# Gated linear-attention block with adaptive norms and a convolutional feed-forward

A Trainium2 kernel in Tile, and a series of changes to it. Each change is traced through the code, then its result is given.

The kernel plans its work as a list `steps`; each entry names the weights it takes and a function `mm` that issues its matmuls, while `side` and `halfway` attach other work to a step. A weight is loaded into a `big` buffer and split into a hi and a lo part in a `wsp` pair (four slots for each of the tags `whi` and `wlo`), so that each product becomes three PE passes that accumulate in a PSUM bank. Weights that `steps` needs again are stored split to DRAM through the list `wstores`; later uses load those parts with `w_load_one`, which consults the host-side table `live` before it takes a `wsp` or `big` pair. The opening steps and the `"own"` steps run under `tc.manual_schedule` for all five engines; in the others Activation and SP keep the written order, and the rest is ordered by data dependencies and by the release of slots.

## The inputs

The reference program's inputs, by name, type and shape:

~~~text
x: float32 [1, 2048, 1024]
c: float32 [1, 1024]
ln1_g: float32 [1, 1024]
ln2_g: float32 [1, 1024]
w_ada: float32 [1, 1024, 6144]
b_ada: float32 [1, 6144]
w_in: float32 [1, 1024, 3600]
lb_params: float32 [1, 512]
w_gk: float32 [1, 16, 256]
b_gk: float32 [1, 256]
gn_a: float32 [1, 128]
gn_b: float32 [1, 128]
w_out: float32 [1, 1024, 1024]
w_up: float32 [1, 1024, 5632]
conv_w: float32 [1, 3, 5632]
conv_b: float32 [1, 5632]
w_down: float32 [1, 2816, 1024]
lnf_g: float32 [1024]
~~~

## The kernel

This version passes the check below. Parts that the changes do not touch are left out, as marked.

~~~python
from collections import defaultdict
from contextlib import ExitStack
import concourse.bass as bass
import concourse.tile as tile
from concourse import mybir
from concourse.masks import make_identity
from concourse._compat import with_exitstack
F32 = mybir.dt.float32
F32R = mybir.dt.float32r
U8 = mybir.dt.uint8
AF = mybir.ActivationFunctionType
ALU = mybir.AluOpType
AX = mybir.AxisListType
ENG = mybir.EngineType
P = 128
S = 2048
D = 1024
KD = D // P
DFF = 2816
NF = DFF // P
T = 512
NT = T // P
NSUB = S // T
CH = 64
HC = CH // 2
RK = 16
GW = T + RK
LEAD = 96
WBUF = 1152
BBUF = 1088
EPS = 1e-6
TINY = 2.0 ** -63
SET_SIGMOID, SET_LNEXP, SET_SILU = 2, 6, 18
FILL = 5
DOWN_ORDER = list(range(FILL, NF)) + list(range(FILL))
DOWN_PAIRS = (6, 5)
DOWN_AT = (0, 6)
W_LOAD, W_PREP = 4, 2
# ... lines 39 to 77 left out
):
    nc = tc.nc
    act, vec, pool, pe, sp = nc.scalar, nc.vector, nc.gpsimd, nc.tensor, nc.sync
    WIDX = {n: i for i, n in enumerate(weight_names())}
    lead = ctx.enter_context(tc.tile_pool(name="lead", bufs=1))
    slots = ctx.enter_context(tc.tile_pool(name="slots", bufs=61))
    wsp = ctx.enter_context(tc.tile_pool(name="wsp", bufs=4))
    bigp = ctx.enter_context(tc.tile_pool(name="bigp", bufs=12))
    dram = ctx.enter_context(tc.tile_pool(name="dram", bufs=1, space=bass.MemoryType.DRAM))
    const = ctx.enter_context(tc.tile_pool(name="const", bufs=1))
    small = ctx.enter_context(tc.tile_pool(name="small", bufs=3))
    psp = ctx.enter_context(tc.tile_pool(name="psp", bufs=8, space=bass.MemoryType.PSUM))
# ... lines 90 to 92 left out
    def slot(dt=F32):
        return slots.tile([P, T], dt, tag="s", name="s")
    def big(dt=F32):
        return bigp.tile([P, BBUF], dt, tag="big", name="big")
    def bank():
        return psp.tile([P, T], F32, tag="ps", name="ps")
    def tiny(n, tag):
        return small.tile([P, n], F32, tag=tag, name=tag)
# ... lines 101 to 114 left out
    def cons(shape, name, dt=F32):
        return const.tile(shape, dt, name=name)
    lead.tile([P, LEAD], F32, name="lead")
# ... lines 118 to 133 left out
    maskf = slots.tile([P, P], F32, tag="s", name="maskf")
# ... lines 135 to 148 left out
    pool.affine_select(
# ... lines 150 to 152 left out
        fill=0.0,
        base=0,
        pattern=[[1, P]],
        channel_multiplier=-1,
# ... lines 157 to 161 left out
    def load_rest():
# ... lines 163 to 166 left out
        sp.dma_start(gk_raw, wgk)
        act.copy(wgk_sb, gk_raw)
        lo = slice(2 * RK, 3 * RK)
        vec.tensor_tensor(wgk_sb[lo], gk_raw[lo], wgk_sb[lo].bitcast(F32), op=ALU.subtract)
        sp.dma_start(bgk_sb, bgk)
        sp.dma_start(gna_sb, gna)
        sp.dma_start(gnb_sb, gnb)
        sp.dma_start(cw_sb.rearrange("p a b -> p (a b)"), cw)
        sp.dma_start(cb_sb, cb)
        sp.dma_start(lnf_sb, lnf)
        mx, e_, sm = tiny(4, "lba"), tiny(4, "lbb"), tiny(4, "lbc")
        vec.tensor_tensor(mx, lb_sb, lb_sb, op=ALU.max)
        vec.tensor_tensor(mx, lb_sb, mx, op=ALU.subtract)
        act.activation(e_, mx, AF.Exp)
        vec.reciprocal(sm, e_)
        vec.tensor_tensor(sm, e_, sm, op=ALU.mult)
        vec.tensor_tensor(lb_sb, sm, sm, op=ALU.subtract)
        vec.tensor_scalar(omlb, lb_sb, -1.0, 1.0, op0=ALU.mult, op1=ALU.add)
    ada_acc = {}
    def ada_start(j):
        ada_acc[j] = []
        for hh in range(2):
            acc = slot()
            pool.memset(acc, 0.0)
            sp.dma_start(acc[0:1, :], b_ada[j - 2 : j - 1, hh * T : (hh + 1) * T])
            ada_acc[j].append(acc)
    ada_raw = {}
    def ada_load(j, k):
        ada_raw[j, k] = []
        for hh in range(2):
            raw = slot()
            sp.dma_start(raw, w_ada[k * P : (k + 1) * P, (j - 2) * D + hh * T : (j - 2) * D + (hh + 1) * T])
            ada_raw[j, k].append(raw)
    def ada_tile(j, k):
        for acc, raw in zip(ada_acc[j], ada_raw.pop((j, k))):
            vec.scalar_tensor_tensor(acc, raw, c_sb[:, k : k + 1], acc, op0=ALU.mult, op1=ALU.add)
    def ada_columns(j, ks):
        acc = ada_acc[j]
        pt = bank()
        for k in ks:
            pe.matmul(
                pt[:, k : k + 1], lhsT=acc[k // 4][:, (k % 4) * P : (k % 4 + 1) * P], rhs=ones[:, 0:1], start=True, stop=True
            )
        return pt[:, ks[0] : ks[-1] + 1], slice(ks[0], ks[-1] + 1)
    def ada_norm2(j, ks):
        pt, kc = ada_columns(j, ks)
        if j == 4:
            vec.scalar_tensor_tensor(gain[1][:, kc], pt, 1.0, g2_sb[:, kc], op0=ALU.add, op1=ALU.mult)
        else:
            vec.tensor_copy({2: gt[0], 3: shift2, 5: gt[1]}[j][:, kc], pt)
    ada1_raw = {}
    def ada1_load(k):
        ada1_raw[k] = []
        for n in range(4):
            raw = slot()
            sp.dma_start(raw, w_ada1[k, n])
            ada1_raw[k].append(raw)
# ... lines 224 to 257 left out
    def ada1_end(k):
# ... lines 259 to 270 left out
        )
    def rstd_start(parts, n):
        v = tiny(n, f"rv{n}")
        r = tiny(n, f"rr{n}")
# ... lines 275 to 278 left out
    def rstd_end(v, r, n):
# ... lines 280 to 284 left out
        return r
    def square_mean(src, dst, n):
        junk = slot()
        act.activation(junk[:, 0 : src.shape[-1]], src, AF.Square, scale=float(n) ** -0.5, accum_out=dst)
# ... lines 289 to 291 left out
    last_use = {}
    def add(names, mm, kind="early", last=0):
        steps.append((names, mm, kind))
        n0 = sum(len(st[0]) for st in steps[:-1])
        for n in range(len(names)):
            last_use[n0 + n] = len(steps) - 1 + (last[n] if isinstance(last, tuple) else last)
        return len(steps) - 1
    def at(i, fn):
        side[i].append(fn)
    halfway = defaultdict(list)
    due = []
    def at_half(i, fn):
        halfway[i].append(fn)
    def run_half():
        while due:
            due.pop(0)()
    def split_passes(a, b):
        return ((a[0], b[0]), (a[0], b[1]), (a[1], b[0]))
    def feature_mm(h, dst):
        def mm(w):
            pt = bank()
            n = 0
            for k in range(KD):
                if k == KD // 2:
                    run_half()
                for wv, hv in split_passes(w[0], h[k]):
                    pe.matmul(
                        pt, lhsT=wv[:, k * P : (k + 1) * P], rhs=hv, start=(n == 0), stop=(n == 3 * KD - 1)
                    )
                    n += 1
            dst.append(pt)
        return mm
    def token_mm(lhs, i, n, banks):
        def mm(w):
            if i == 0:
                banks.extend(bank() for _ in range(NT))
            for tt in range(NT):
                for k2 in range(2):
                    k = 2 * i + k2
                    ps = split_passes(lhs[k], w[0])
                    for m, (hv, wv) in enumerate(ps):
                        pe.matmul(
                            banks[tt],
                            lhsT=hv[:, tt * P : (tt + 1) * P],
                            rhs=wv[:, k2 * T : (k2 + 1) * T],
                            start=(i == 0 and k2 == 0 and m == 0),
                            stop=(i == n - 1 and k2 == 1 and m == 2),
                        )
        return mm
    def norm_T(xn, sg, dst, k):
        norm_end(norm_turn(xn, k), sg, dst, k, vec)
    def norm_turn(xn, k):
# ... lines 344 to 347 left out
        return pt
    def norm_end(pt, sg, dst, k, hi_engine, between=None):
        hf = slot()
        shift = m1_sb[:, k, 1:2] if sg == 0 else shift2[:, k : k + 1]
# ... lines 352 to 377 left out
    def norm1_rstd(s):
        return rstd_end(*rstd_start(n1.pop(s), 4), 4)
# ... lines 380 to 397 left out
    def row_parts(acc):
# ... lines 399 to 401 left out
        return hi, lo
    def rstd_row(parts):
        n_ = parts[0].shape[-1]
        pt = bank()[:, 0:n_]
# ... lines 406 to 422 left out
    def norm1_parts(s):
        nacc[s] = row_parts(nacc[s])
    def norm1_stats(s):
        rrow[s] = rstd_row(nacc.pop(s))
# ... lines 427 to 441 left out
    x1_d = [[dram.tile([P, D], F32, name=f"x1d{s}_{k}") for k in range(4)] for s in range(NSUB)]
    acts_d = [[dram.tile([P, D], F32, name=f"actd{i}_{f}") for f in range(NF)] for i in range(2)]
    T_d = [[[dram.tile([P, T], F32, name=f"td{i}_{t}_{p}") for p in range(NF // 2)] for t in range(4)] for i in range(2)]
    h12_d = [[dram.tile([P, T], F32, name=f"h12d{i}_{k}") for k in range(4)] for i in range(2)]
    def x1_of(s, j):
        return x1[s][j % 4][:, (j // 4) * T : (j // 4 + 1) * T]
    def resid_load(s):
        x1[s] = []
        for k in range(4):
            t_ = big()
            for half in range(2):
                k0 = (k + 4 * half) * P
                sp.dma_start(t_[:, half * T : (half + 1) * T], xt_d[k0 : k0 + P, s * T : (s + 1) * T])
            x1[s].append(t_)
# ... lines 456 to 464 left out
    def norm2_T(s, ks):
        for k in ks:
            h1T.setdefault(s, {})[k] = parts_of(norm2_f32(s, k))
    def c3(t_, n=CH):
        return t_.rearrange("p (c t) -> p c t", t=n)
    class Unit:
        def __init__(self, sc, qscale, st, heads):
            self.sc, self.qscale, self.st, self.heads = sc, qscale, st, heads
# ... lines 473 to 522 left out
        def stage_c(self):
# ... lines 524 to 533 left out
            for n, hd in enumerate(self.heads):
# ... lines 535 to 537 left out
                if not last:
                    pool.memset(qp[hd["hi"] :], 0.0)
                o4 = qp.rearrange("p (n two t) -> p n two t", two=2, t=CH)
                self.qmul(o4[rs, :, 0], q4[rs, :, 0], b4[rs, :, 0])
                pool.tensor_tensor(
                    o4[rs, :, 1],
                    self.qx[rs],
                    dv[rs, :, 0:1].broadcast_to([hd["hi"] - hd["lo"], NT, CH]),
                    op=ALU.mult,
                )
                self.qp.append(qp)
                if last and hd["lo"]:
                    pool.memset(qp[: hd["lo"]], 0.0)
            self.kt = slot()
            act.copy(self.kt, pt)
            self.q = None
            self.e4 = None
# ... lines 555 to 557 left out
        def scores(self, hd):
            kt_t, qt_t = self.e2, self.e1
            lo, hi, v, col = hd["lo"], hd["hi"], hd["v"], hd["col"]
            sb = bank()
            for p in range(NT):
                for r0 in range(0, P, HC):
                    c0, c1 = p * P + r0, p * P + (r0 // CH + 1) * CH
                    pe.matmul(
                        sb[r0 : r0 + HC, c0:c1],
                        lhsT=kt_t[lo:hi, c0 : c0 + HC],
                        rhs=qt_t[lo:hi, c0:c1],
                        start=True,
                        stop=True,
                        tile_position=(lo, r0),
                    )
                pe.matmul(
                    sb[0:CH, p * P + CH : (p + 1) * P],
                    lhsT=self.kx[lo:hi, p, :],
                    rhs=self.qx[lo:hi, p, :],
                    start=True,
                    stop=True,
                )
            sct = slot().rearrange("p (n t) -> p n t", t=P)
            pool.memset(sct, 0.0)
            sv = sb.rearrange("p (n t) -> p n t", t=P)
            for c0 in range(0, P, HC):
                rs = slice(c0, c0 + HC)
                mk = mask[rs, c0:P].unsqueeze(1).broadcast_to([HC, NT, P - c0])
                vec.copy_predicated(sct[rs, :, c0:P], mk, sv[rs, :, c0:P])
            self.sct.append(sct)
        def stage_d2(self):
            for hd in self.heads[1:]:
                self.scores(hd)
            ub = bank()
            for p in range(NT):
                for hd in self.heads:
                    lo, hi, v, col = hd["lo"], hd["hi"], hd["v"], hd["col"]
                    pe.matmul(
                        ub[lo:hi, p * P : (p + 1) * P],
                        lhsT=self.kt[:, p * P + lo : p * P + hi],
                        rhs=v[p][:, col : col + P],
                        start=True,
                        stop=True,
                    )
            self.sp = slots.tile([P, NT - 1, P], F32, tag="s", name="sprev")
            prev = St[self.st]
            for p in range(NT - 1):
                vec.scalar_tensor_tensor(
                    self.sp[:, p], prev, self.dp[:, p : p + 1], ub[:, p * P : (p + 1) * P], op0=ALU.mult, op1=ALU.add
                )
                prev = self.sp[:, p]
            self.ub = ub
            self.kt = self.kx = self.qx = None
            self.e1 = self.e2 = None
        def stage_e(self):
# ... lines 613 to 680 left out
    def plan_A(s, hurry):
# ... lines 682 to 710 left out
        if first:
            targets = [pf[0], pf[1], pf[2], pf[3], pkb[0], pkb[1]]
            def start_mm(k):
                def mm(w):
                    if k == 0:
                        for t_ in targets:
                            t_.append(bank())
                    for j, t_ in enumerate(targets):
                        if j == (2 if k == 0 else 1):
                            mid(k)
                        for m, (wv, hv) in enumerate(split_passes(w[0], h[k])):
                            pe.matmul(
                                t_[0],
                                lhsT=wv[:, j * P : (j + 1) * P],
                                rhs=hv,
                                start=(k == 0 and m == 0),
                                stop=(k == KD - 1 and m == 2),
                            )
# ... lines 729 to 731 left out
            for hd in range(4):
                tick[f"f{hd}"] = i
        else:
            for hd in range(4):
                tick[f"f{hd}"] = add([f"f{hd}"], feature_mm(h, pf[hd]))
        def section(name, banks, src=h):
            w4 = []
            wide = name == "ga"
            stride = GW if wide else T
            cuts = [(0, T // 2), (T // 2, GW)] if wide else [(0, T)]
            def token(tt):
                def mm(w):
                    w4.extend(w)
                    pts = [bank() for _ in cuts]
                    m = 0
                    for kp in range(4):
                        if kp == 2:
                            run_half()
                        for k2 in range(2):
                            for hv, wv in split_passes(src[2 * kp + k2], w4[kp]):
                                for pt, (c0, c1) in zip(pts, cuts):
                                    pe.matmul(
                                        pt[:, 0 : c1 - c0],
                                        lhsT=hv[:, tt * P : (tt + 1) * P],
                                        rhs=wv[:, k2 * stride + c0 : k2 * stride + c1],
                                        start=(m == 0),
                                        stop=(m == 23),
                                    )
                                m += 1
                    banks.append(pts if wide else pts[0])
                return mm
            for tt in range(NT):
                names = [f"{name}{i}" for i in range(4)] if tt == 0 else []
                tick[f"{name}{tt}"] = add(names, token(tt), "hold" if tt < NT - 1 else "late", NT - 1)
        section("ga", bga)
        for j in range(2):
            if not first:
                tick[f"kb{j}"] = add([f"kb{j}"], feature_mm(h, pkb[j]))
            tick[f"qb{j}"] = add([f"qb{j}"], feature_mm(h, pqb[j]))
        section("ia", bia)
        tick["q0"] = add(["q0"], feature_mm(h, pq[0]))
        section("vb", bvb)
        for hd in range(1, 4):
            tick[f"q{hd}"] = add([f"q{hd}"], feature_mm(h, pq[hd]))
        section("gb", bgb)
        pout = [[] for _ in range(KD)]
        wo = {}
        def part(j, ks):
            if 0 in ks:
                pout[j].append(bank())
            for k in ks:
                for m, (wv, hv) in enumerate(split_passes(wo[j], oT[k])):
                    pe.matmul(
                        pout[j][0],
                        lhsT=wv[:, k * P : (k + 1) * P],
                        rhs=hv,
                        start=(k == 0 and m == 0),
                        stop=(k == KD - 1 and m == 2),
                    )
            if KD - 1 in ks:
                del wo[j]
        def parts(js, ks):
            def mm(w):
                if 0 in ks:
                    wo.update(zip(js, w))
                for j in js:
                    part(j, ks)
            return mm
        add(["o0", "o1"], parts((0, 1), (0, 1)), last=(3, 4))
        add(["o2", "o3"], parts((2, 3), (0, 1)), "hold", last=(4, 5))
        add([], parts(range(4), (2, 3)), "hold")
        for j in range(4):
            tick[f"o{j}"] = add([], parts((j,), (4, 5, 6, 7)), "late" if j in (1, 2) else "hold")
        for j in range(4, KD):
            tick[f"o{j}"] = add([f"o{j}"], feature_mm(oT, pout[j]))
        end = len(steps)
        def evac_f(hd):
            pt = pf[hd].pop()
            if hd == 0:
                table(SET_SIGMOID)
            sg[hd], kk[hd] = slot(), slot()
            act.activation(sg[hd], pt, AF.Sigmoid)
# ... lines 814 to 816 left out
        for hd in range(4):
            at(tick[f"f{hd}"] + 1, lambda hd=hd: evac_f(hd))
        def evac_ga(tt):
            if tt == 0:
                gx["t"] = slot()[:, 0 : NT * 3 * RK].rearrange("p (t c r) -> p t c r", c=3, r=RK)
            t_ = slot()
            for n, pt in enumerate(bga[tt]):
                tn = t_[:, n * T // 2 : (n + 1) * T // 2]
                act.activation(tn, pt[:, 0 : T // 2], AF.Sigmoid)
                vec.tensor_tensor(tn, tn, pt[:, 0 : T // 2], op=ALU.mult)
            act.copy(gx["t"][:, tt, 1], pt[:, T // 2 : T // 2 + RK])
            tv = t_.rearrange("p (n t) -> p n t", t=P)
            pool.tensor_tensor(tv, tv, gna_sb.unsqueeze(1).broadcast_to([P, 4, P]), op=ALU.mult)
            ga.append(t_)
            bga[tt] = None
            if tt == NT - 1:
                table(SET_LNEXP)
        def evac_copy(banks, dst, tt):
            t_ = slot()
            act.copy(t_, banks[tt])
# ... lines 837 to 870 left out
        def take_q(u, lst):
            u.q = lst.pop()
# ... lines 873 to 910 left out
        at(t_r + 7, u1.stage_c)
        i3 = tick["ia3"] + 1
        at(i3, units[1].stage_a)
        at(i3 + 1, units[1].stage_b)
# ... lines 915 to 917 left out
        at(i3 + 5, units[3].stage_b)
        for i, u in enumerate(units):
            at(tick[f"q{i}"] + 1, lambda u=u, i=i: (take_q(u, pq[i]), u.stage_c()))
        v3 = tick["vb3"]
        D_ = [tick["q0"] + 2, v3 + 3, v3 + 4, v3 + 5]
        for i, u in enumerate(units):
            at(D_[i], u.stage_d)
            at_half(D_[i], u.stage_d2)
            at_half(D_[i] + 1, u.stage_e)
            at(D_[i] + 2, u.stage_f)
            at(D_[i] + 3, lambda u=u: u.stage_g(oT))
        for j, u in enumerate(gunits):
            at(v3 + 1 + j, u.stage_d)
            at_half(v3 + 1 + j, u.stage_d2)
            at(v3 + 2 + j, u.stage_e)
            at(v3 + 3 + j, lambda u=u: u.stage_f(gnb_sb))
        tg = tick["gb3"] + 1
        at(tg, gate_gb)
        at(tg, u0.stage_f2)
        at(tg + 1, lambda: u0.stage_g(oT))
        at(tg + 1, u1.stage_f2)
        at(tg + 2, lambda: u1.stage_g(oT))
        at(tick["gb0"], lambda: resid_load(s))
        at(tick["gb0"], lambda: big_pairs.__setitem__(0, 2))
        if s:
            at(base, lambda: big_pairs.__setitem__(0, 4))
        at(end, lambda: big_pairs.__setitem__(0, 0))
        def out_evac(j):
            xt = x1_of(s, j)
            vec.scalar_tensor_tensor(xt, pout[j].pop(), gt[0][:, j : j + 1], xt, op0=ALU.mult, op1=ALU.add)
            nacc[s] = sq_add(nacc.get(s), xt, vec if j >= 6 and hurry else pool)
            if j >= 4:
                sp.dma_start(x1_d[s][j - 4], x1[s][j - 4][:, 0:D])
            if j == KD - 1:
                nacc[s] = row_parts(nacc[s])
        def norm2_rstd():
            rrow2[s] = rstd_row(nacc.pop(s))
        for j in range(KD):
            at(tick[f"o{j}"] + 1, lambda j=j: out_evac(j))
        if hurry:
            at(end, lambda: between.append(norm2_rstd))
        else:
            at(end + 1, norm2_rstd)
        return tick, end
    class hT_proxy:
        def __init__(self, s):
            self.s = s
        def __getitem__(self, k):
            return hT[self.s][k]
    cap = [None]
    big_pairs = [0]
    between = []
    def names_before(i):
        return sum(len(steps[n][0]) for n in range(i))
    def plan_ffn(sg):
        s0, s1 = 2 * sg, 2 * sg + 1
        A = acts_d[sg]
        B = {n: [] for n in ("T1", "T2", "T3", "T4", "22", "12")}
        info = {"first": len(steps)}
        stores = []
        def flush():
# ... lines 979 to 981 left out
        def taps(idx):
            return [cw_sb[:, idx, j : j + 1] for j in range(3)]
# ... lines 984 to 1004 left out
            def mm(w):
                flush()
                if m:
                    load_partner(f)
                    fore[f] = slot()
                    sp.dma_start(fore[f], A[f][:, 0:T])
                    for g in list(made):
                        diff_a(g)
                        diff_b(g)
                pts = []
                for wi in range(2):
                    feature_mm(h1T[(s0, s1)[m]], pts)([w[wi]])
                    while between:
                        between.pop()()
                conv_unit(f, m, *pts)
# ... lines 1020 to 1053 left out
        def pair():
            return tuple(wsp.tile([P, WBUF], F32R, tag=f"w{c}", name=f"w{c}") for c in ("hi", "lo"))
        def load_u(f):
            for d_, n in ((ua, "ua"), (uv, "uv")):
                d_[f] = big()
                sp.dma_start(d_[f][:, 0:D], wt[WIDX[f"{n}{f}"]])
# ... lines 1060 to 1062 left out
        def sum3(f):
            vec.tensor_tensor(uv[f][:, 0:T], ua[f][:, 0:T], uv[f][:, 0:T], op=ALU.subtract)
        def sum24(f):
            r24[f] = big()
            vec.tensor_tensor(r24[f][:, 0:T], r1.pop(f)[:, 0:T], ua[f][:, 0:T], op=ALU.subtract)
            vec.tensor_tensor(r24[f][:, T:D], ua.pop(f)[:, T:D], r24[f][:, 0:T], op=ALU.subtract)
        def hi_of(dst, f, src, n):
            dst[f] = pair()
            act.copy(dst[f][0][:, 0:n], src[f][:, 0:n])
        def lo_of(dst, f, src, n):
            hi, lo = dst[f]
            vec.tensor_tensor(lo[:, 0:n], src[f][:, 0:n], hi[:, 0:n].bitcast(F32), op=ALU.subtract)
# ... lines 1075 to 1087 left out
        def P4(f):
            product(X[f], w3.pop(f), 1, B["T4"], False)
# ... lines 1090 to 1092 left out
        def P6(f):
            product(X[f], w24[f], 0, B["T2"], False)
        def P3(f):
            product(Y[f], w24.pop(f), 1, B["22"], False)
        def P7(f):
            product(X[f], w3[f], 0, B["T3"], False)
# ... lines 1099 to 1101 left out
        def save_halo(f, c):
            act.copy(halo[:, f + c * NF, :], ct[c, f][:, D : D + 2])
# ... lines 1104 to 1115 left out
        def silu(f):
            act.activation(cvt[0, f][:, 0:D], cvt[0, f][:, 0:D], AF.Silu)
# ... lines 1118 to 1158 left out
        def c22(f):
            vec.tensor_tensor(ct[1, f][:, 2 + T : 2 + D], X[f], p5.pop(f), op=ALU.add)
        def c21(f):
            act.copy(ct[1, f][:, 2 : 2 + T], X.pop(f))
# ... lines 1163 to 1174 left out
        def strassen(f, prev, nxt, nxt2, prev2):
            def t0():
                P1(f)
                h1T.pop(s0, None)
                flush()
                if prev is not None:
                    c22(prev)
                hi_of(w24, f, r24, D)
                lo_of(w24, f, r24, D)
                if prev2 is not None:
                    diff_a(prev2)
# ... lines 1186 to 1216 left out
            def t4():
                P3(f)
                flush()
                if prev is not None:
                    load_partner(prev)
                act.copy(ct[0, f][:, 2 + T : 2 + D], X[f])
                if prev is not None:
                    save_halo(prev, 1)
                    tap_vec(prev, 1)
                if nxt is not None:
                    hi_of(wA, nxt, ua, D)
                else:
                    for k in range(4):
                        B["12"].append(parts_of(back[k]))
                    back.clear()
            def t5():
                if nxt is not None:
                    P5(nxt)
                c12(f)
                if nxt is not None:
                    lo_of(wA, nxt, ua, D)
                    sum3(nxt)
                open_ct(f, 1)
            def t6():
                P7(f)
                if nxt is not None:
                    sum24(nxt)
                    copy5(nxt)
                tap_act(f, 0)
                save_halo(f, 0)
                if prev is not None:
                    gate(prev)
                if nxt2 is not None:
                    load_u(nxt2)
                if nxt is None:
                    w_load()
            def s_cap():
                if nxt is None:
                    cap[0] = names_before(info["i1"] + FILL)
                    big_pairs[0] = 2
                    for k in range(4):
                        back.append(slot())
                        sp.dma_start(back[k], h12_d[sg][k])
                    w_load(bigs_only=True)
            def t0_():
                s_cap()
                t0()
            for fn in (t0_, t1, t2, t3, t4, t5, t6):
                add([], fn, "own")
        back = []
        def last_block(f):
            c22(f)
            tap_vec(f, 0)
            P4(f)
            silu(f)
            c21(f)
# ... lines 1273 to 1282 left out
            h1T[s1].update({4 + k: B["22"][k] for k in range(4)})
            B.clear()
        SF = list(range(FILL, NF))
        i0 = len(steps)
        at(i0, lambda: cap.__setitem__(0, names_before(i0 + FILL)))
        at(i0, lambda: table(SET_SILU))
        for f in range(FILL):
            add([f"ua{f}", f"uv{f}"], plain(f, 0))
        at(i0 + 1, lambda: build("T1"))
        at(i0 + 2, lambda: build("22"))
        at(i0 + 2, lambda: build("T2"))
        at(i0 + 3, lambda: build("T3"))
        at(i0 + 3, lambda: load_u(SF[0]))
        at(i0 + 4, lambda: build("T4"))
# ... lines 1297 to 1305 left out
        SEQ = ("P1", "P2", "P5", "P6", "P3", "P7", "P4")
# ... lines 1307 to 1309 left out
        WA_OF = {"P1": ("11",), "P2": ("12",), "P5": ("21", "22"), "P6": ("11",), "P3": ("12",), "P7": ("11", "21"), "P4": ("22",)}
# ... lines 1311 to 1325 left out
        def split_op(ci, p, n):
            op[ci, p, n] = parts_of(raw.pop((ci, p, n)))
# ... lines 1328 to 1416 left out
        XM = {"P2": (0, 0), "P3": (1, 0), "P7": (1, 4), "P4": (0, 4)}
# ... lines 1418 to 1421 left out
            def mm(w):
                flush()
                if p in XM:
                    x_load(XM[p][0], jp + XM[p][1])
                if u + W_LOAD < len(units):
                    load_w(u + W_LOAD)
                if u + W_PREP < len(units):
                    prep_w(u + W_PREP)
                st = u // 4
                if jp == 1 and st + 2 < len(stages):
                    load_op(*stages[st + 2])
                if st + 1 < len(stages):
                    ci_, p_ = stages[st + 1]
                    n = DOWN_PAIRS[ci_]
                    for n_ in range(jp * n // 4, (jp + 1) * n // 4):
                        split_op(ci_, p_, n_)
                if p == "P1":
                    DX[jp] = bank()
                elif p == "P2":
                    DZ[jp] = bank()
                elif p == "P5":
                    DY[jp] = bank()
                pt = DZ[jp] if p == "P2" else DY[jp] if p in ("P5", "P3") else DX[jp]
                if halves:
                    return
                dproduct(u, pt, p in ("P1", "P2", "P5"))
                del wop[u]
                after(u)
                if jp == 3:
                    for k in range(DOWN_PAIRS[ci]):
                        del op[ci, p, k]
                if sg == 0 and u == len(units) - 4:
                    cap[0] = None
                    big_pairs[0] = 4
                    w_load(bigs_only=True)
# ... lines 1457 to 1493 left out
        else:
# ... lines 1495 to 1497 left out
                def mm(w):
                    if cols.start == 0:
                        prepare(w)
                    dproduct(u, DX[jp], False, cols)
                    after(u, cols)
                return mm
            for n in range(2):
                cols = slice(n * T // 2, (n + 1) * T // 2)
                for u in range(n_u, len(units)):
                    add([], half_unit(u, cols), "unit")
            at(e_ + 1, lambda: finish_parts(1))
# ... lines 1509 to 1511 left out
            at(e_ + 8, lambda: (finish_parts(0, slice(T // 2, T)), finish(0, slice(T // 2, T))))
        info["i1"] = i1
        return info
    def plan_norm1(s, i0, i1, per=2):
        at(i0, lambda: norm1_loadT(s))
        at(i0 + 1, lambda: norm1_sums(s))
        at(i0 + 2, lambda: norm1_parts(s))
        at(i0 + 3, lambda: norm1_stats(s))
        for n in range(KD // per):
            at(i1 + n, lambda n=n: norm1_T(s, range(per * n, per * (n + 1))))
    def plan_norm2(s, i1):
        for n in range(4):
            at(i1 + n, lambda n=n: norm2_T(s, (2 * n, 2 * n + 1)))
    ada_seq = [(j, k) for j in (2, 4, 3, 5) for k in range(KD)]
    def plan_ada(i0, i1):
        def one(j, k):
            if k == 0:
                ada_start(j)
            ada_tile(j, k)
        for n, (j, k) in enumerate(ada_seq):
            i = i0 + 2 * n if j == 2 else i1 + n - KD
            at(i - 1, lambda j=j, k=k: ada_load(j, k))
            at(i, lambda j=j, k=k: one(j, k))
            if k == KD - 1:
                at(i + 2, lambda j=j: ada_norm2(j, range(0, 4)))
                at(i + 3, lambda j=j: (ada_norm2(j, range(4, 8)), ada_acc.pop(j)))
    for sgi in range(2):
        s0, s1 = 2 * sgi, 2 * sgi + 1
        tick0, end0 = plan_A(s0, False)
        if sgi == 0:
            plan_ada(tick0["ga0"] + 1, end0 + 1)
        plan_norm1(s1, tick0["gb0"], tick0["gb3"] + 1)
        tick1, end1 = plan_A(s1, True)
        plan_norm2(s0, tick1["gb3"] + 1)
        info = plan_ffn(sgi)
        if sgi == 0:
            s2, i5 = s1 + 1, info["last"]
            at(info["i1"], lambda: norm1_loadT(s2))
            at(info["i1"] + 1, lambda: (norm1_sums(s2), xT.pop(s2)))
            at(info["i1"] + 2, lambda: norm1_parts(s2))
            at(i5 - 26, lambda: norm1_stats(s2))
            at(i5 + 21, lambda: norm1_loadT(s2))
            for n in range(4):
                at(i5 + 24 + n, lambda n=n: norm1_T(s2, (2 * n, 2 * n + 1)))
    seq = [n for names, _, _ in steps for n in names]
    raws, wsplit = {}, {}
    cur = [0, 0]
    START = [f"f{h}" for h in range(4)] + ["kb0", "kb1"]
    ws_d = [dram.tile([P, 6, D], F32, name=f"wsd{c}") for c in range(2)]
    parts_d = {}
    first_use = {}
    for i, n in enumerate(seq):
        first_use.setdefault(n, i)
    again = set()
    for i, n in enumerate(seq):
        if n in START or first_use[n] != i:
            again.add(n)
    def part_of(n, c):
        if n in START:
            return ws_d[c][:, START.index(n)]
        if (n, c) not in parts_d:
            w = 2 * GW if n[:2] == "ga" else D
            parts_d[n, c] = dram.tile([P, w], F32, name=f"wp{n}_{c}")
        return parts_d[n, c]
    def is_loaded(i):
        return seq[i][0] != "s" and (seq[i] in START or first_use[seq[i]] != i)
    live = {}
    now = [0]
    wstores = []
    def w_flush(n=None):
        for dst, src in wstores[:n]:
            sp.dma_start(dst, src.bitcast(F32))
        del wstores[:n]
    def limit():
        return len(seq) if cap[0] is None else cap[0]
    def w_used(step):
        for i in [i for i in live if last_use[i] <= step]:
            del live[i]
    def w_load_one(i, bigs_only=False):
        kinds = list(live.values())
        if kinds.count("wsp") < 4 and not bigs_only:
            live[i] = "wsp"
            hl = [wsp.tile([P, WBUF], F32R, tag=f"w{c}", name=f"w{c}") for c in ("hi", "lo")]
        elif kinds.count("big") < big_pairs[0]:
            live[i] = "big"
            hl = [big(F32R) for _ in range(2)]
        else:
            return False
        res = []
        for c, t_ in enumerate(hl):
            src = part_of(seq[i], c)
            t_ = t_[:, 0 : src.shape[-1]]
            sp.dma_start(t_.bitcast(F32), src)
            res.append(t_)
        wsplit[i] = tuple(res)
        return True
    def w_load(bigs_only=False):
        while cur[1] < limit() and is_loaded(cur[1]) and w_load_one(cur[1], bigs_only):
            cur[1] += 1
            cur[0] = max(cur[0], cur[1])
    def w_dma(upto):
        while cur[0] < min(upto, limit()):
            i = cur[0]
            if is_loaded(i):
                break
            t_ = big()
            if seq[i][0] == "s":
                t_ = t_[:, 0 : 6 * P]
                sp.dma_start(t_, ws[int(seq[i][1:])])
            elif seq[i][:2] == "ga":
                t_ = t_[:, 0 : 2 * GW]
                sp.dma_start(t_, wg[int(seq[i][2:])])
            else:
                t_ = t_[:, 0:D]
                sp.dma_start(t_, wt[WIDX[seq[i]]])
            raws[i] = t_
            cur[0] += 1
    def w_split(upto, need=False):
        while cur[1] < min(upto, limit()):
            i = cur[1]
            if is_loaded(i):
                if not w_load_one(i):
                    assert not need, seq[i]
                    return
                cur[1] += 1
                cur[0] = max(cur[0], cur[1])
                continue
            w_dma(i + 1)
            hi, lo = (wsp.tile([P, WBUF], F32R, tag=f"w{c}", name=f"w{c}") for c in ("hi", "lo"))
            raw = raws.pop(i)
            n = raw.shape[-1]
            hi, lo = hi[:, 0:n], lo[:, 0:n]
            split_into(hi, lo, raw, lo_engine=pool if seq[i][0] == "s" else None)
            live[i] = "wsp"
            wsplit[i] = (hi, lo)
            if seq[i][0] == "s":
                k = int(seq[i][1:])
                for c, t_ in enumerate((hi, lo)):
                    wstores.append((ws_d[c][:, :, k * P : (k + 1) * P], t_.rearrange("p (j c) -> p j c", c=P)))
            elif seq[i] in again:
                for c, t_ in enumerate((hi, lo)):
                    wstores.append((part_of(seq[i], c), t_))
            cur[1] += 1
    act.activation(c_sb, c_sb, AF.Silu)
    table(SET_LNEXP)
# ... lines 1657 to 1659 left out
    sp.dma_start(b1_sb.rearrange("p k m -> p (k m)"), b_ada1)
    w_dma(1)
    for k in range(1, 3):
        ada1_load(k)
        w_dma(k + 1)
    ptr = 0
    with tc.manual_schedule(engines={ENG.Activation, ENG.DVE, ENG.PE, ENG.Pool, ENG.SP}):
# ... lines 1667 to 1675 left out
                    ada1_sum(k, n)
        def start_h(k):
            pt = norm_turn(xn1[0], k)
            ada1_end(k)
            first, rest = ((0, 1), (2, 3)) if k == 0 else ((1, 2), (3,))
            norm_end(pt, 0, hT[0], k, None, lambda: start_sums(k + 1, first))
            start_sums(k + 2, (0,))
            start_sums(k + 1, rest)
        def mid(k):
            if k + 3 < KD:
                ada1_load(k + 3)
            w_dma(k + 4)
            w_flush()
            w_split(k + 2)
            if k + 1 < KD:
                start_h(k + 1)
            if k < 2:
                for tt in (2 * k, 2 * k + 1):
                    scale_x(tt, 1, act)
            if k == 6:
                load_rest()
        def keep_warm(n):
            pt = bank()
            for _ in range(n):
                pe.matmul(pt, lhsT=ident, rhs=resets, start=True, stop=True)
        keep_warm(6)
        norm1_squares(0)
        rstd0 = norm1_rstd(0)
        scale_x(0, 0, act)
        scale_x(1, 0, vec)
        scale_x(2, 0, vec)
        scale_x(3, 0, vec)
        ada1_direct(0)
        w_split(1)
        start_h(0)
        keep_warm(1)
        for k in range(KD):
            steps[k][1]([wsplit.pop(k)])
            w_used(k)
            ptr += 1
        del xn1[0]
    for i, (names, mm, kind) in enumerate(steps):
        if i < KD:
            continue
        if kind == "own":
            with tc.manual_schedule(engines={ENG.Activation, ENG.DVE, ENG.PE, ENG.Pool, ENG.SP}):
                mm()
            assert i not in side and i not in halfway
            continue
        if kind == "unit":
            for fn in side.pop(i, ()):
                fn()
            mm(None)
            continue
        stored = len(wstores)
        w_split(ptr + len(names), True)
        w = [wsplit.pop(ptr + n) for n in range(len(names))]
        ptr += len(names)
        if kind == "early":
            w_split(ptr + 2)
        for fn in side.pop(i, ()):
            fn()
        w_dma(min(ptr + 4, cur[1] + 3))
        w_flush(None if steps[i + 1 : i + 2] and steps[i + 1][2] == "own" else stored)
        due.extend(halfway.pop(i, ()))
        mm(w)
        run_half()
        w_used(i)
        w_load()
        if kind == "late":
            w_split(ptr + 2)
    for fn in side.pop(len(steps), ()):
        fn()
    assert not side and not inner and not halfway
_OUT = (D, S)
def layouts(inputs):
# ... lines 1752 to 1754 left out
    def feat(w, c0):
        return w[:, c0 : c0 + P].reshape(KD, P, P).transpose(1, 0, 2).reshape(P, D)
    def tok(w, kp, c0):
        return w[2 * P * kp : 2 * P * (kp + 1), c0 : c0 + T].reshape(2, P, T).transpose(1, 0, 2).reshape(P, D)
    QA, FA, IA, GA, QB, KB, VB, GB, RB = 0, 512, 1024, 1536, 2048, 2304, 2560, 3072, 3584
    def one(n):
        if n[0] == "f":
            return feat(w_in, FA + P * int(n[1:]))
        if n[:2] == "qb":
            return feat(w_in, QB + P * int(n[2:]))
        if n[:2] == "kb":
            return feat(w_in, KB + P * int(n[2:]))
        if n[0] == "q":
            return feat(w_in, QA + P * int(n[1:]))
        if n[:2] in ("ia", "vb", "gb"):
            return tok(w_in, int(n[2:]), {"ia": IA, "vb": VB, "gb": GB}[n[:2]])
        if n[0] == "o":
            return feat(w_out, P * int(n[1:]))
        if n[:2] == "ua":
            return feat(w_up, P * int(n[2:]))
        return feat(w_up, DFF + P * int(n[2:]))
# ... lines 1776 to 1781 left out
    arrays = {
# ... lines 1783 to 1799 left out
        "wgk": np.tile(f("w_gk")[0], (3, 1)),
# ... lines 1801 to 1808 left out
def kernel(**inputs):
# ... lines 1810 to 1813 left out
    args = [
        nc.dram_tensor(f"in_{n}", a.shape, mybir.dt.from_np(a.dtype), kind="ExternalInput").ap()
        for n, a in arrays.items()
    ]
    args.append(nc.dram_tensor("out", _OUT, F32, kind="ExternalOutput").ap())
# ... lines 1819 to 1823 left out
~~~

## The check

Each version is built for the chip and then run in the instruction-level simulator with its race detector on. The run must end, and the outputs must be finite and agree with the reference within bounds. A version can fail by a data race (a PSUM bank conflict among them), a semaphore race, a deadlock, NaN or inf, wrong values, a read of memory that it has not written, or a refusal by the build. The simulator fills memory that was never written with NaN and refuses most reads of bytes that still belong to an earlier tile. Tile gives a tile its slot at its first write; tiles of one tag take their slots in the order in which the code first writes them, while other ready work may be reordered; a deadlock over slots is found when the kernel is built.

## Change 1, to the kernel above

~~~diff
--- before.py
+++ after.py
@@ -1578,10 +1578,10 @@
     live = {}
     now = [0]
     wstores = []
-    def w_flush(n=None):
-        for dst, src in wstores[:n]:
+    def w_flush():
+        for dst, src in wstores:
             sp.dma_start(dst, src.bitcast(F32))
-        del wstores[:n]
+        wstores.clear()
     def limit():
         return len(seq) if cap[0] is None else cap[0]
     def w_used(step):
@@ -1685,7 +1685,6 @@
             if k + 3 < KD:
                 ada1_load(k + 3)
             w_dma(k + 4)
-            w_flush()
             w_split(k + 2)
             if k + 1 < KD:
                 start_h(k + 1)
@@ -1711,7 +1710,6 @@
         keep_warm(1)
         for k in range(KD):
             steps[k][1]([wsplit.pop(k)])
-            w_used(k)
             ptr += 1
         del xn1[0]
     for i, (names, mm, kind) in enumerate(steps):
@@ -1727,7 +1725,6 @@
                 fn()
             mm(None)
             continue
-        stored = len(wstores)
         w_split(ptr + len(names), True)
         w = [wsplit.pop(ptr + n) for n in range(len(names))]
         ptr += len(names)
@@ -1736,7 +1733,7 @@
         for fn in side.pop(i, ()):
             fn()
         w_dma(min(ptr + 4, cur[1] + 3))
-        w_flush(None if steps[i + 1 : i + 2] and steps[i + 1][2] == "own" else stored)
+        w_flush()
         due.extend(halfway.pop(i, ()))
         mm(w)
         run_half()
~~~

The change makes w_flush issue every queued entry of wstores, and drops the w_flush call in mid(k) and the w_used(k) call in the opening loop. Two things are to be checked: whether each queued store of the opening weights reads its wsp tile before a later w_split takes that buffer, and whether live still gives w_load_one a true count after the opening steps.

In the opening, `w_split(1)` splits the first weight and `mid(k)` calls `w_split(k + 2)`, which splits weight k + 1. Each split takes one `whi` and one `wlo` tile of `wsp` (`bufs=4`) and appends two stores that read them to `wstores`. The first `w_flush` now stands in the loop over `steps`, which skips `i < KD`. It is reached at step 8, after the whole `tc.manual_schedule` block, whose engine list includes `ENG.SP`.

At `mid(3)` the fifth weight is split. `wstores` holds eight entries, none issued, and the four `whi` slots belong to the first four weights. The fifth `hi` waits for a slot; the slot waits for the first weight's store; the store is traced behind the block, and SP and Activation keep the written order, so it comes behind the loads that `ada1_load(7)` issues in `mid(4)`; these write tiles of tag `s` that come after the `hf` of `start_h(4)`, which Activation writes behind the copy into the fifth `hi`. The circle is closed.

Only `w_load_one` counts the entries of `live`. The names `ga0` to `ga3` are at their first use and bypass it, and `w_used(i)` at step 8 drops all eight old entries before `w_load()`. The count does no harm; the fifth `whi` never gets a slot.

Verdict: it deadlocks.

Result: the version deadlocked.

~~~text
DeadlockException: Deadlock detected!
Tile whi_625 (needed by I-627, InstTensorCopy from kernel.py::111) is waiting for a slot of tag 'whi' (without tag= or offset=, a tile's tag is its name) of pool 'wsp' (bufs=4); all of that tag's slots are held by whi_396, whi_450, whi_507, whi_567.
If the tiles on a line above must be live at the same time, raise bufs= for their tag or give some of them another tag.
  line 1816, in kernel: with tile.TileContext(nc) as tc:
~~~

## Change 2, to the kernel above

~~~diff
--- before.py
+++ after.py
@@ -1249,15 +1249,14 @@
                 if nxt2 is not None:
                     load_u(nxt2)
                 if nxt is None:
-                    w_load()
+                    w_split(cur[1] + 2)
             def s_cap():
                 if nxt is None:
                     cap[0] = names_before(info["i1"] + FILL)
-                    big_pairs[0] = 2
                     for k in range(4):
                         back.append(slot())
                         sp.dma_start(back[k], h12_d[sg][k])
-                    w_load(bigs_only=True)
+                    w_dma(cur[1] + 3)
             def t0_():
                 s_cap()
                 t0()
~~~

In the final Strassen block, the change replaces w_load with w_split(cur[1] + 2), replaces w_load(bigs_only=True) with w_dma(cur[1] + 3), and no longer sets big_pairs to 2. Two things are to be checked: whether the wsp tiles that w_split takes in t6 can be freed given the pairs last_block still reads, and whether later w_split calls with need=True always find a buffer.

`s_cap` moves `cap[0]` to `names_before(info["i1"] + FILL)`. The names this opens are repeated `ua` and `uv` weights, for which `is_loaded` is true, so `w_dma(cur[1] + 3)` meets its `break` and takes nothing. In `t6`, `live` is empty: `w_used` dropped the fill steps' entries and `"own"` steps have no names. `w_split(cur[1] + 2)` therefore takes two `wsp` pairs. `P3(f)` in `t4` pops `w24`, and `P4(f)` in `last_block` pops `w3`. Both products read only their own pair and an entry of `B`, so two slots come free without either load. The `w_load()` that stood here took four pairs, so the new call asks for less.

Each plain step reads `w[0]` and `w[1]`. At its end `w_used(i)` removes those two, which leaves at most two `wsp` entries, and `w_load()` fills `live` back up to four within `limit()`, needing no `big` pair while `big_pairs[0]` is 0. The slots it takes were last read by matmuls earlier in the code. The next step's two names are thus always in `wsplit`, `w_split(ptr + len(names), True)` finds `cur[1]` at or past its bound, and its `assert` is never reached.

Verdict: it passes the check.

Result: the version passed the check.

## Change 3, to the kernel above

~~~diff
--- before.py
+++ after.py
@@ -1578,10 +1578,10 @@
     live = {}
     now = [0]
     wstores = []
-    def w_flush(n=None):
-        for dst, src in wstores[:n]:
+    def w_flush():
+        for dst, src in wstores:
             sp.dma_start(dst, src.bitcast(F32))
-        del wstores[:n]
+        wstores.clear()
     def limit():
         return len(seq) if cap[0] is None else cap[0]
     def w_used(step):
@@ -1727,7 +1727,6 @@
                 fn()
             mm(None)
             continue
-        stored = len(wstores)
         w_split(ptr + len(names), True)
         w = [wsplit.pop(ptr + n) for n in range(len(names))]
         ptr += len(names)
@@ -1736,7 +1735,7 @@
         for fn in side.pop(i, ()):
             fn()
         w_dma(min(ptr + 4, cur[1] + 3))
-        w_flush(None if steps[i + 1 : i + 2] and steps[i + 1][2] == "own" else stored)
+        w_flush()
         due.extend(halfway.pop(i, ()))
         mm(w)
         run_half()
~~~

The change makes w_flush issue all of wstores at each step, including stores queued by that step's own w_split calls. Two things are to be checked: whether no store placed on the SP queue before mm(w) waits for a split that itself needs work queued behind that store, and whether each store still reads its wsp tile before the buffer is reused.

`w_flush()` stands behind the `need=True` and the `"early"` call of `w_split` and in front of `mm(w)`. The Trainium skill's page "DMA: Bandwidth & Descriptors" says that a semaphore wait happens on the issuing sequencer before dispatch, so a waiting store delays later SP work. Its split needs a raw load, which `w_dma` issues earlier, and a `wsp` slot. An `"early"` step with one name holds it and two ahead, three pairs; with two names it holds four; a section step is `"hold"` or, as the last of its section, `"late"`, and holds its own four. Every other pair was last read by an `mm` earlier in the code. `o4` and `o5` are split after the `mm` of `tick["o1"]`, when `o0` and `o1` are done. Nothing behind a store is needed.

After a flush in the loop over `steps`, only a `"late"` split can queue stores, for at most two weights. The next step flushes them before its `mm(w)`, while those weights are still unread and keep their slots. The last fill weights are split by the `"early"` call one step before their own, whose flush empties `wstores`; `cap` then stops further splits, and `pair()` takes `wsp` from the last fill step on. In the opening, `mid(k)` still flushes weight k before splitting weight k + 1, and step 8 flushes the weight that `mid(7)` split. Each store precedes every reuse.

Verdict: it passes the check.

Result: the version passed the check.

## Change 4, on top of change 3

~~~diff
--- before.py
+++ after.py
@@ -1249,15 +1249,14 @@
                 if nxt2 is not None:
                     load_u(nxt2)
                 if nxt is None:
-                    w_load()
+                    w_split(cur[1] + 2)
             def s_cap():
                 if nxt is None:
                     cap[0] = names_before(info["i1"] + FILL)
-                    big_pairs[0] = 2
                     for k in range(4):
                         back.append(slot())
                         sp.dma_start(back[k], h12_d[sg][k])
-                    w_load(bigs_only=True)
+                    w_dma(cur[1] + 3)
             def t0_():
                 s_cap()
                 t0()
~~~

In the final Strassen block, the change replaces w_load with w_split(cur[1] + 2) and w_load(bigs_only=True) with w_dma(cur[1] + 3), leaving big_pairs as it was. Two things are to be checked: whether the plain steps that follow find their weights loaded or a buffer free when need=True, and whether w_split in t6 takes only wsp buffers whose remaining readers do not wait on its loads.

The plain steps behind the last Strassen block take repeated `ua` and `uv` names, so `is_loaded` sends them to `w_load_one`. With `live` empty after the fill steps, `w_split(cur[1] + 2)` in `t6` enters the first two as `"wsp"`; `w_dma(cur[1] + 3)` had met its `break` and taken nothing. Each plain step reads two weights. `w_used(i)` then removes them, at most two entries remain, and `w_load()` goes on while `kinds.count("wsp") < 4`, so the next two names are in `wsplit` before their step. With `big_pairs[0]` at 0 no `big` pair is asked for, and the call with `need=True` has nothing left to load.

The two loads in `t6` need two of four slots. The version it starts from clears `wstores` in each fill step's `w_flush()`, so no queued store still holds a pair. `w24` is popped by `P3(f)` in `t4`, in front of the loads. `w3` is popped by `P4(f)` in `last_block`, a product of that pair and `B["T4"]`, neither of which comes from these loads. Both slots are released whatever the loads do.

Verdict: it passes the check.

Result: the version passed the check.
